# A change to a kernel

A Trainium2 kernel in Tile. Each change is traced through the code before it is run; then its result is given, and at the end why.

## The inputs

From the reference program:

~~~python
D_MODEL = 2048
BATCH = 1
SEQ = 256
DEPTH = 1
N_MEM = 256
EPS = 1e-5
D_MIX = D_MODEL
D_A = D_MIX // 2
D_B = D_MIX - D_A
CHUNK = 128
A_GROUPS = 8
A_GROUP_DIM = D_A // A_GROUPS
HEAD_DIM = 64
B_Q_HEADS = D_B // HEAD_DIM
B_KV_HEADS = 2
B_GROUP = B_Q_HEADS // B_KV_HEADS
WINDOW = 128
BLOCK = 128
X_HEADS = 4
X_HEAD_DIM = D_MODEL // X_HEADS
D_FF = 5632
IN_COLS = 2 * D_A + D_B + 2 * B_KV_HEADS * HEAD_DIM
NEG = -1e30
kernel_name = "hybrid_sgu_swa_sink_macaron_layer"
_drawn_inputs = setup_inputs
def setup_inputs(seed: int = 0) -> dict:
    key = jax.random.key(seed)
    ks = jax.random.split(key, 32)
    L, D, F = DEPTH, D_MODEL, D_FF
    def nrm(k, shape, scale):
        return jax.random.normal(k, shape, dtype=jnp.float32) * scale
    def gain(k, shape):
        return 1.0 + 0.05 * jax.random.normal(k, shape, dtype=jnp.float32)
    return {
        "x": nrm(ks[0], (BATCH, SEQ, D), 1.0),
        "mem": nrm(ks[1], (BATCH, N_MEM, D), 1.0),
        "g_ffn1": gain(ks[2], (L, D)),
        "w1_gate": nrm(ks[3], (L, D, F), D ** -0.5),
        "w1_up": nrm(ks[4], (L, D, F), D ** -0.5),
        "w1_down": nrm(ks[5], (L, F, D), F ** -0.5),
        "g_mix": gain(ks[6], (L, D)),
        "w_in": nrm(ks[7], (L, D, IN_COLS), D ** -0.5),
        "g_v": gain(ks[8], (L, D_A)),
        "w_s": nrm(ks[9], (L, A_GROUPS, CHUNK, CHUNK), 0.5 * CHUNK ** -0.5),
        "b_s": 1.0 + 0.1 * jax.random.normal(ks[10], (L, A_GROUPS, CHUNK), dtype=jnp.float32),
        "sinks": nrm(ks[11], (L, B_Q_HEADS), 0.5),
        "g_a_out": gain(ks[12], (L, D_A)),
        "g_b_out": gain(ks[13], (L, D_B)),
        "w_out": nrm(ks[14], (L, D_MIX, D), D_MIX ** -0.5),
        "g_x": gain(ks[15], (L, D)),
        "g_mem": gain(ks[16], (L, D)),
        "w_xq": nrm(ks[17], (L, D, D), D ** -0.5),
        "w_xkv": nrm(ks[18], (L, D, 2 * D), D ** -0.5),
        "w_xo": nrm(ks[19], (L, D, D), D ** -0.5),
        "g_ffn2": gain(ks[20], (L, D)),
        "w2_gate": nrm(ks[21], (L, D, F), D ** -0.5),
        "w2_up": nrm(ks[22], (L, D, F), D ** -0.5),
        "w2_down": nrm(ks[23], (L, F, D), F ** -0.5),
        "g_final": gain(ks[24], (D,)),
    }
def setup_inputs(seed=0):
    import zlib
    import numpy as np
    out = dict(_drawn_inputs(seed))
    spreads = {}
    factors = {'g_v': 7.448, 'sinks': 4.316, 'g_x': 8.0, 'g_mem': 8.0, 'g_ffn2': 3.952}
    for name, (base, spread) in spreads.items():
        noise = np.random.default_rng([zlib.crc32(name.encode()), seed]).standard_normal(out[name].shape)
        drawn = base * np.exp(spread * noise) if base else spread * noise
        out[name] = __import__('jax').numpy.asarray(drawn.astype(out[name].dtype))
    for name, factor in factors.items():
        out[name] = (out[name] * factor).astype(out[name].dtype)
    return out
~~~

## The kernel

This version passes the check below.

~~~python
from contextlib import ExitStack
import concourse.bass as bass
import concourse.tile as tile
from concourse import mybir
from concourse.masks import make_identity
from concourse._compat import with_exitstack
F32 = mybir.dt.float32
F32R = mybir.dt.float32r
AF = mybir.ActivationFunctionType
ALU = mybir.AluOpType
AX = mybir.AxisListType
P = 128
T = 256
TB = 2
D = 2048
DA = 1024
EPS = 1e-5
WARM = 12
NEG = -1e30
NG = D // 512
G_FFN1, G_MIX, G_X, G_MEM, G_FFN2, G_Y, B_S = 0, 16, 32, 48, 64, 80, 96
N_SMALL = 104
@with_exitstack
def layer_kernel(
    ctx: ExitStack,
    tc: tile.TileContext,
    x: bass.AP,
    xT: bass.AP,
    mem: bass.AP,
    memT: bass.AP,
    small: bass.AP,
    rows: bass.AP,
    sinks: bass.AP,
    wsT: bass.AP,
    w1_gu: bass.AP,
    w1_down: bass.AP,
    w_in: bass.AP,
    w_in_kv: bass.AP,
    w_out: bass.AP,
    w_xq: bass.AP,
    w_xkv: bass.AP,
    w_xo: bass.AP,
    w2_gu: bass.AP,
    w2_down: bass.AP,
    out: bass.AP,
):
    nc = tc.nc
    ctx.enter_context(tc.manual_schedule(engines={mybir.EngineType.PE}))
    const = ctx.enter_context(tc.tile_pool(name="const", bufs=1))
    stream = ctx.enter_context(tc.tile_pool(name="stream", bufs=2))
    fp = ctx.enter_context(tc.tile_pool(name="fp", bufs=14))
    mid = ctx.enter_context(tc.tile_pool(name="mid", bufs=12))
    tmp = ctx.enter_context(tc.tile_pool(name="tmp", bufs=7))
    tiny = ctx.enter_context(tc.tile_pool(name="tiny", bufs=4))
    acc = ctx.enter_context(tc.tile_pool(name="acc", bufs=4, space=bass.MemoryType.PSUM))
    trp = ctx.enter_context(tc.tile_pool(name="trp", bufs=4, space=bass.MemoryType.PSUM))
    uid = [0]
    def nm(s):
        uid[0] += 1
        return f"{s}_{uid[0]}"
    def m4(s):
        return mid.tile([P, 1024], F32, tag="m4", name=nm(s))
    def s2(s):
        return tmp.tile([P, 512], F32, tag="s2", name=nm(s))
    def bank(s):
        return trp.tile([P, 512], F32, tag="tr", name=nm(s))
    sm = const.tile([P, N_SMALL], F32, name="sm")
    nc.scalar.dma_start(sm, small)
    raw0 = s2("n0r").rearrange("p (k t) -> p k t", k=2)
    nc.scalar.dma_start(raw0, xT[:T, :].rearrange("(k p) t -> p k t", p=P))
    ones = const.tile([P, P], F32, name="ones")
    nc.vector.memset(ones, 1.0)
    def silu_table():
        t = tiny.tile([P, 1], F32, tag="warmed", name=nm("warmed"))
        return nc.scalar.activation(t, ones[:, :1], AF.Silu)
    silu_table()
    wps = bank("warm")
    for i in range(WARM):
        nc.tensor.matmul(wps[:, :P], ones, ones, start=True, stop=True)
    ident = const.tile([P, P], F32, name="ident")
    make_identity(nc, ident)
    snk = const.tile([P, 16], F32, name="snk")
    nc.gpsimd.dma_start(snk, sinks.to_broadcast([P, 16]))
    mhalf = const.tile([P, 2], F32, name="mhalf")
    nc.gpsimd.memset(mhalf, -0.5)
    band = const.tile([P, 256], F32, name="band")
    nc.gpsimd.memset(band, 0.0)
    nc.gpsimd.affine_select(
        out=band[:, :P], in_=band[:, :P], compare_op=ALU.is_gt, fill=NEG,
        base=0, pattern=[[1, P]], channel_multiplier=-1,
    )
    nc.gpsimd.affine_select(
        out=band[:, P:], in_=band[:, P:], compare_op=ALU.is_ge, fill=NEG,
        base=0, pattern=[[-1, P]], channel_multiplier=1,
    )
    h = const.tile([P, TB, D], F32, name="h")
    last_mean = [None]
    def rstd_of(parts, n, width, nt=TB):
        ss = tiny.tile([P, nt], F32, tag="ss", name=nm("ss"))
        if n > 1:
            nc.vector.tensor_reduce(out=ss, in_=parts, axis=AX.X, op=ALU.add)
        else:
            ss = parts.rearrange("p t n -> p (t n)")
        ms = tiny.tile([P, nt], F32, tag="ms", name=nm("ms"))
        last_mean[0] = nc.vector.tensor_scalar(ms, ss, 1.0 / width, EPS, op0=ALU.mult, op1=ALU.add)
        rs = tiny.tile([P, nt], F32, tag="rs", name=nm("rs"), bufs=8)
        nc.gpsimd.tensor_tensor(rs, ms, mhalf[:, :nt], ALU.pow)
        return rs
    def square_into(parts_ap, src, width):
        junk = s2("junk")
        nc.scalar.activation(junk[:, :width], src, AF.Square, accum_out=parts_ap)
    def split_scaled(hi, lo, src, g):
        nc.scalar.activation(hi, src, AF.Copy, scale=g)
        nc.vector.scalar_tensor_tensor(
            out=lo, in0=src, scalar=g, in1=hi.bitcast(F32), op0=ALU.mult, op1=ALU.subtract
        )
    def split(hi, lo, src):
        nc.scalar.copy(hi, src)
        nc.vector.tensor_tensor(lo, src, hi.bitcast(F32), ALU.subtract)
    def products(o, passes):
        for i, (a, b) in enumerate(passes):
            nc.tensor.matmul(o, a, b, start=i == 0, stop=i == len(passes) - 1)
    BASE = {
        "N": ("A11", "A21", "A12", "A22"),
        "C": ("A11", "A12", "A21", "A22"),
        "S": ("A21", "A11", "A22", "A12"),
    }
    SUMS = {"N": (), "C": ("S3", "S5"), "S": ("S3", "S1", "S2", "S4")}
    shared = []
    def form(s):
        return [fp.tile([P, 4, P], F32R, tag=t, name=nm(s + t)) for t in ("fh", "fl")]
    class Pair:
        def __init__(self, s, kind, base=None):
            self.kind = kind
            self.base = base or form(s)
            if kind == "S":
                self.sums = form(s)
            elif kind == "C":
                if not shared:
                    shared.append(form(s))
                    self.sums = [t[:, :2, :] for t in shared[0]]
                else:
                    self.sums = [t[:, 2:, :] for t in shared.pop()]
        def __getitem__(self, name):
            names, part = BASE[self.kind], self.base
            if name not in names:
                names, part = SUMS[self.kind], self.sums
            i = names.index(name)
            return part[0][:, i, :], part[1][:, i, :]
    def fill(s, p, raw):
        f = s2(s + "f").rearrange("p (k t) -> p k t", k=4)
        if p.kind == "C":
            f = f[:, :2, :]
            nc.vector.tensor_tensor(f, raw[:, 0:2, :], raw[:, 2:4, :], ALU.subtract)
        elif p.kind == "S":
            nc.vector.tensor_tensor(
                f[:, 0:2, :], raw[:, 0:1, :].to_broadcast([P, 2, P]), raw[:, 1:3, :], ALU.subtract
            )
        split(p.base[0], p.base[1], raw)
        if p.kind == "S":
            nc.vector.tensor_tensor(f[:, 2, :], raw[:, 1, :], f[:, 1, :], ALU.subtract)
            nc.vector.tensor_tensor(f[:, 3, :], raw[:, 3, :], f[:, 2, :], ALU.subtract)
        if p.kind != "N":
            split(p.sums[0], p.sums[1], f)
    def laid(kind, k, tb):
        return BASE[kind].index(f"A{tb + 1}{k + 1}")
    def transposed(s, kind, src):
        ps = bank(s).rearrange("p (k t) -> p k t", k=4)
        for k in range(2):
            for tb in range(TB):
                nc.tensor.transpose(ps[:, laid(kind, k, tb), :], src(tb, k), ident)
        return ps
    def row_tile(kind, v, k):
        return v[:, k::2, :] if kind == "C" else v[:, 2 * k:2 * k + 2, :]
    def pair_from_rows(s, kind, src, gcol):
        ps = transposed(s, kind, src)
        p = Pair(s, kind)
        if kind != "N":
            raw = s2(s + "r").rearrange("p (k t) -> p k t", k=4)
        for k in range(2):
            g = sm[:, gcol + k:gcol + k + 1]
            if kind == "N":
                hi, lo = [row_tile("N", t, k) for t in p.base]
                split_scaled(hi, lo, row_tile("N", ps, k), g)
            else:
                nc.scalar.activation(row_tile(kind, raw, k), row_tile(kind, ps, k), AF.Copy, scale=g)
        if kind != "N":
            fill(s, p, raw)
        return p
    def pair_from_dram(s, srcT, i, gcol, base=None, raw=None):
        if raw is None:
            raw = s2(s + "r").rearrange("p (k t) -> p k t", k=2)
            nc.sync.dma_start(raw, srcT[i * T:(i + 1) * T, :].rearrange("(k p) t -> p k t", p=P))
        p = Pair(s, "N", base)
        for k in range(2):
            c = gcol + 2 * i + k
            hi, lo = [row_tile("N", t, k) for t in p.base]
            split_scaled(hi, lo, raw[:, k, :].rearrange("p (b t) -> p b t", b=2), sm[:, c:c + 1])
        return p
    def pair_normalized(s, kind, srcT, i, gcol, by_token):
        raw = s2(s + "r").rearrange("p (k t) -> p k t", k=4)
        src = srcT[i * T:(i + 1) * T, :].rearrange("(k p) t -> p k t", p=P)
        for tb in range(TB):
            a, b = laid(kind, 0, tb), laid(kind, 1, tb)
            nc.gpsimd.dma_start(raw[:, a:b + 1:b - a, :], src[:, :, tb * P:(tb + 1) * P])
        turned = 1 if kind == "S" else 0
        for k in range(2):
            c = gcol + 2 * i + k
            o = row_tile(kind, raw, k)
            nc.vector.scalar_tensor_tensor(
                out=o, in0=o, scalar=sm[:, c:c + 1], in1=by_token[:, turned:turned + 2, :],
                op0=ALU.mult, op1=ALU.mult,
            )
        p = Pair(s, kind)
        fill(s, p, raw)
        return p
    SLOT = {"B12": 0, "B11": 1, "B22": 2, "B21": 3}
    PRODUCTS = {
        "N": (
            ("P2", ("A11", "B11"), ("A12", "B21")),
            ("Q3", ("A11", "B12"), ("A12", "B22")),
            ("R", ("A21", "B12"), ("A22", "B22")),
            ("Q4", ("A21", "B11"), ("A22", "B21")),
        ),
        "C": (
            ("P2", ("A11", "B11"), ("A12", "B21")),
            ("Q5", ("A21", "B12"), ("A22", "B22")),
            ("Q3", ("S3", "B12"), ("S5", "B22")),
            ("Q4", ("A21", "B11"), ("A22", "B21")),
        ),
        "S": (
            ("P1", ("A11", "B11")),
            ("P2", ("A12", "B21")),
            ("Q3", ("S4", "B22")),
            ("Q5", ("S1", "T1")),
            ("Q7", ("S3", "T3")),
            ("Q6", ("S2", "T2")),
            ("Q4", ("A22", "T4")),
        ),
    }
    def load(s, w, kind, pieces):
        raw = stream.tile([P, 4, 512], F32, tag="raw", name=nm(s + "w"), bufs=3)
        wh = stream.tile([P, 4, 512], F32R, tag="wh", name=nm(s + "wh"))
        wl = stream.tile([P, 4, 512], F32R, tag="wl", name=nm(s + "wl"))
        b = {name: (wh[:, i, :], wl[:, i, :]) for name, i in SLOT.items()}
        if kind == "S":
            t = stream.tile([P, 3, 512], F32, tag="t", name=nm(s + "t"))
            th = stream.tile([P, 3, 512], F32R, tag="th", name=nm(s + "th"), bufs=1)
            tl = stream.tile([P, 3, 512], F32R, tag="tl", name=nm(s + "tl"), bufs=1)
            nc.sync.dma_start(raw[:, 0, :], w[:, 1, :])
            nc.sync.dma_start(t[:, 0, :], w[:, 2, :])
            nc.sync.dma_start(raw[:, 1:, :], w[:, 1:, :])
            nc.gpsimd.dma_start(raw[:, 0, :], w[:, 0, :], accum_op=ALU.add)
            nc.gpsimd.dma_start(t[:, 0, :], w[:, 0, :], accum_op=ALU.add)
            split(wh, wl, raw)
            nc.vector.tensor_tensor(t[:, 1, :], raw[:, 0, :], raw[:, 2, :], ALU.add)
            nc.vector.tensor_tensor(t[:, 2, :], t[:, 1, :], raw[:, 3, :], ALU.add)
            split(th, tl, t)
            b["T1"] = b.pop("B12")
            for i, name in enumerate(("T3", "T2", "T4")):
                b[name] = th[:, i, :], tl[:, i, :]
        elif pieces:
            for i in pieces:
                nc.sync.dma_start(raw[:, i, :], w[:, i, :])
                split(wh[:, i, :], wl[:, i, :], raw[:, i, :])
        else:
            nc.sync.dma_start(raw, w)
            split(wh, wl, raw)
        return b
    chunks_done = {}
    class Unit:
        def __init__(self, s, kinds, late=("P1", "Q6", "Q7", "R"), alone=(), sparse=False):
            self.s = s
            self.late = late if "S" in kinds else ()
            self.kinds = kinds
            self.left = {}
            for kind in kinds:
                for name, *terms in PRODUCTS[kind]:
                    self.left[name] = self.left.get(name, 0) + 3 * len(terms)
            self.alone = alone
            self.sparse = sparse
            self.begun = set()
            self.banks = {}
        def __getitem__(self, name):
            return self.banks[name]
        def multiply(self, kind, p, b, by_bank):
            steps, behind = [], []
            for name, *terms in PRODUCTS[kind]:
                if name not in self.banks:
                    pool, tag = (trp, "tr") if name in self.late else (acc, "acc")
                    self.banks[name] = pool.tile([P, 512], F32, tag=tag, name=nm(self.s + name))
                for an, bn in terms:
                    (ah, al), (bh, bl) = p[an], b[bn]
                    steps += [(name, ah, bh), (name, al, bh)]
                    last = steps if by_bank or (kind == "S" and bn[0] == "B") else behind
                    last.append((name, ah, bl))
            for n, (name, x, y) in enumerate(steps + behind):
                self.left[name] -= 1
                nc.tensor.matmul(
                    self.banks[name], x, y, start=name not in self.begun, stop=self.left[name] == 0
                )
                self.begun.add(name)
                if n % 6 == 5:
                    side_step()
            chunks_done[self.s] = chunks_done.get(self.s, 0) + 1
    side = []
    now = [0]
    held = [False]
    def side_add(gen):
        side.append([now[0], gen])
    def side_run(item):
        try:
            item[0] = now[0] + next(item[1])
        except StopIteration:
            side.remove(item)
    tight = [False]
    piece = [0]
    def side_step():
        now[0] += 1
        if not held[0] and not (tight[0] and now[0] < piece[0] + 3):
            for item in side:
                if item[0] <= now[0]:
                    piece[0] = now[0]
                    side_run(item)
                    return
    def until(done):
        while not done():
            side_run(side[0])
    def have(pairs, i):
        until(lambda: pairs[i] is not None)
        return pairs[i]
    pending = []
    later = []
    def flush():
        while pending:
            u, i, p, b, post = pending.pop(0)
            if u.late and all(name in u.left for name in u.late):
                held[0] = u.kinds.index("S") <= i <= u.kinds.rindex("S")
            held[0] = held[0] or i in u.alone
            tight[0] = u.sparse and u.kinds.index("S") <= i <= u.kinds.rindex("S")
            u.multiply(u.kinds[i], p(), b, i in (0, len(u.kinds) - 1))
            held[0] = False
            if post is not None:
                with tc.high_priority():
                    post()
    emptied = []
    def push(u, i, w, p, post=None, pieces=None):
        with ExitStack() as order:
            if emptied:
                order.enter_context(tc.issue_after(emptied.pop().ins))
            b = load(u.s, w, u.kinds[i], pieces)
        flush()
        pending.append((u, i, p, b, post))
        for n, f in [x for x in later if x[0] == 0]:
            f()
        later[:] = [(n - 1, f) for n, f in later if n]
    BLOCKS = (("P2", 0, 0), ("Q3", 0, 1), ("R", 1, 1), ("Q4", 1, 0))
    def unit(s, w, cb, pairs, beside=None):
        u = Unit(s, "N" * 8)
        for i in range(8):
            if beside is not None:
                beside(i)
            push(u, i, w[i, cb], lambda i=i: have(pairs, i))
        flush()
        return {(tb, j): u[name] for name, tb, j in BLOCKS}
    def narrow_unit(s, w, pairs):
        ps = [acc.tile([P, 512], F32, tag="acc", name=nm(s)) for _ in range(TB)]
        for c in range(2):
            raw = stream.tile([P, 8, 256], F32, tag="raw", name=nm(s + "w"), bufs=3)
            wh = stream.tile([P, 8, 256], F32R, tag="wh", name=nm(s + "wh"))
            wl = stream.tile([P, 8, 256], F32R, tag="wl", name=nm(s + "wl"))
            nc.sync.dma_start(raw, w[c, 0])
            split(wh, wl, raw)
            for k in range(8):
                p = have(pairs, (c * 8 + k) // 2)
                side_step()
                for tb in range(TB):
                    hi, lo = p[f"A{tb + 1}{k % 2 + 1}"]
                    for i, (x, y) in enumerate(((hi, wh), (lo, wh), (hi, wl))):
                        nc.tensor.matmul(
                            ps[tb][:, :256], x, y[:, k, :],
                            start=c + k + i == 0, stop=c == 1 and k == 7 and i == 2,
                        )
        return ps
    KINDS = "CCSCSCSC"
    KINDS_O = "NNNSNSSN"
    HALVES_O = ("NNNNNNSN", "NNNSNSNN")
    LATE_O = ("P1", "Q5", "Q6", "Q7")
    KINDS_D = "NNNNSNSN" + "NNSNSNN" + "NNSNSNN"
    def seven_early(u, got):
        for name in ("p1", "v", "z"):
            got[name] = s2(u.s + name)
        nc.scalar.copy(got["p1"], u["P1"])
        nc.vector.tensor_tensor(got["v"], u["Q6"], got["p1"], ALU.subtract)
        nc.vector.tensor_tensor(got["z"], u["Q7"], got["v"], ALU.add)
    def seven_late(u, got, dst):
        p1, v, z = got["p1"], got["v"], got["z"]
        nc.vector.tensor_tensor(dst(0, 0), u["P2"], p1, ALU.add)
        nc.vector.tensor_tensor(dst(1, 1), u["Q5"], z, ALU.add)
        nc.vector.tensor_tensor(v, u["Q5"], v, ALU.add)
        nc.vector.tensor_tensor(dst(0, 1), u["Q3"], v, ALU.add)
        nc.vector.tensor_tensor(dst(1, 0), u["Q4"], z, ALU.subtract)
    def seven_unit(s, w, cb, pairs, dst):
        u = Unit(s, KINDS, sparse=True)
        got = {}
        for i in range(8):
            push(
                u, i, w[i, cb], lambda i=i: have(pairs, i),
                lambda i=i: seven_early(u, got) if i == 6 else seven_late(u, got, dst) if i == 7 else None,
            )
        flush()
    def adds(s, c, j0, on_block=None):
        def hb(tb, j):
            return h[:, tb, (j0 + j) * 512:(j0 + j + 1) * 512]
        def add(into, src, tb, j, op=ALU.add):
            nc.vector.scalar_tensor_tensor(
                out=into, in0=src, scalar=c, in1=hb(tb, j), op0=ALU.mult, op1=op
            )
        def early(u):
            p1, v, z = s2(s + "p1"), s2(s + "v"), s2(s + "z")
            nc.scalar.activation(p1, u["P1"], AF.Copy, scale=c)
            nc.vector.scalar_tensor_tensor(
                out=v, in0=u["Q6"], scalar=c, in1=p1, op0=ALU.mult, op1=ALU.subtract
            )
            nc.vector.scalar_tensor_tensor(
                out=z, in0=u["Q7"], scalar=c, in1=v, op0=ALU.mult, op1=ALU.add
            )
            for j, tb in ((1, 0), (1, 1)):
                add(hb(tb, j), u["Q5"], tb, j)
            def rest():
                nc.vector.tensor_tensor(hb(0, 0), hb(0, 0), p1, ALU.add)
                nc.vector.tensor_tensor(hb(0, 1), hb(0, 1), v, ALU.add)
                nc.vector.tensor_tensor(hb(1, 1), hb(1, 1), z, ALU.add)
                nc.vector.tensor_tensor(hb(1, 0), hb(1, 0), z, ALU.subtract)
            if on_block is None:
                later.append((2, rest))
            else:
                later.append((0, rest))
        def late(u):
            for name, tb, j in BLOCKS:
                add(hb(tb, j), u[name], tb, j)
                if on_block is not None:
                    on_block(j0 + j, tb)
        return early, late
    def added_unit(s, w, cb, pairs, on_block):
        kinds = HALVES_O[cb]
        u = Unit(s, kinds, LATE_O)
        early, end = adds(s, 1.0, 2 * cb, on_block)
        last = len(kinds) - 1
        for i in range(len(kinds)):
            push(
                u, i, w[i, cb],
                lambda i=i: (have(pairs, 7 if i == kinds.index("S") else i), pairs[i])[1],
                lambda i=i: early(u) if i == kinds.rindex("S") else end(u) if i == last else None,
            )
    def ffn(s, get, rs, wgu, wd, on_block, first=None):
        acts = [None] * 22
        pairs = [None] * 22
        def rows_done(c, rows_):
            a = m4(s + "a").rearrange("p (q k t) -> p q k t", q=2, k=4)
            def work():
                for q in range(2):
                    yield 6 if q == 0 else 1
                    ps = transposed(
                        s + "a", KINDS_D[2 * c + q],
                        lambda tb, k: rows_[tb][:, (2 * q + k) * P:(2 * q + k + 1) * P],
                    )
                    nc.scalar.copy(a[:, q], ps)
                    acts[2 * c + q] = a[:, q]
            side_add(work())
        def gated(up, sg, r, tb):
            last = nc.scalar.activation(
                sg[1], sg[0], AF.Silu, scale=1.0 if r is None else r[:, tb:tb + 1]
            )
            if r is None:
                nc.vector.tensor_tensor(sg[1], up, sg[1], ALU.mult)
            else:
                nc.vector.scalar_tensor_tensor(
                    out=sg[1], in0=up, scalar=r[:, tb:tb + 1], in1=sg[1], op0=ALU.mult, op1=ALU.mult
                )
            return last
        def inner(i):
            if pairs[i] is None:
                raw = have(acts, i)
                pairs[i] = Pair(s + "a", KINDS_D[i])
                fill(s + "a", pairs[i], raw)
        def gu_unit(c):
            got = {}
            def late(u):
                r = rs()
                c22 = s2(s + "u")
                at = {(0, 0): got["p1"], (1, 1): c22, (0, 1): got["v"], (1, 0): got["z"]}
                seven_late(u, got, lambda tb, j: at[tb, j])
                gated(at[0, 1], (at[0, 0], at[0, 0]), r, 0)
                gated(c22, (at[1, 0], at[1, 0]), r, 1)
                rows_done(c, (at[0, 0], at[1, 0]))
            u = Unit(s + "g", KINDS)
            for i in range(8):
                if c == 10 and i > 1:
                    inner(i - 2)
                push(
                    u, i, wgu[i, c], lambda i=i: get(i),
                    lambda i=i: seven_early(u, got) if i == 6 else late(u) if i == 7 else None,
                )
        def plain_gu_unit(c):
            pairs_, prep, rs0 = first
            u = Unit(s + "g", "N" * 8, alone=(7,))
            def late():
                r = rs0()
                sg = [s2(s + "sg") for _ in range(TB)]
                for tb, (g, up) in enumerate((("P2", "Q3"), ("Q4", "R"))):
                    last = gated(u[up], (u[g], sg[tb]), r, tb)
                emptied.append(last)
                rows_done(c, sg)
            for i in range(8):
                prep(8 * c + i)
                push(
                    u, i, wgu[i, c], lambda i=i: have(pairs_, i), late if i == 7 else None,
                    pieces=(1, 3, 0, 2) if c + i == 0 else None,
                )
        for c in range(11):
            if first is not None and c == 0:
                plain_gu_unit(c)
            else:
                gu_unit(c)
        spans = ((0, 8), (8, 15), (15, 22))
        turns = [[i for q in parts for i in range(*spans[q])] for parts in ((0,), (0, 1), (1, 2), (2,))]
        seq = [i for t in turns for i in t]
        at = 0
        for n, idx in enumerate(turns):
            half = n % 2
            kinds = "".join(KINDS_D[i] for i in idx)
            u = Unit(s + "d", kinds)
            early, late = adds(s + "d", 0.5, 2 * half, on_block if n > 1 else None)
            for q, i in enumerate(idx):
                for ahead in seq[at:at + 7]:
                    inner(ahead)
                at += 1
                push(
                    u, q, wd[i, half], lambda i=i: pairs[i],
                    lambda q=q, u=u, early=early, late=late, kinds=kinds:
                        early(u) if q == kinds.rindex("S") else late(u) if q == len(kinds) - 1 else None,
                )
        flush()
    def next_norm(s, gcol, kinds="NNNNNNNN"):
        mixed = "S" in kinds
        parts = tiny.tile([P, TB, NG], F32, tag="parts", name=nm("parts"))
        pairs = [None] * 8
        done = [0] * NG
        st = {}
        def on_block(j, tb):
            square_into(parts[:, tb, j:j + 1], h[:, tb, j * 512:(j + 1) * 512], 512)
            done[j] += 1
            if not mixed:
                if done[j] == TB:
                    make(j, lambda tb, c: h[:, tb, c:c + P])
            elif j < 2:
                if done[0] + done[1] == 2 * TB:
                    st["est"] = rstd_of(parts[:, :, :2], 2, 1024)
                    for i in range(2):
                        scaled(i)
            elif done[j] == TB:
                scaled(j)
        def scaled(j):
            r = m4(s + "s").rearrange("p (b c) -> p b c", b=TB)
            for tb in range(TB):
                nc.scalar.activation(
                    r[:, tb], h[:, tb, j * 512:(j + 1) * 512], AF.Copy, scale=st["est"][:, tb:tb + 1]
                )
            make(j, lambda tb, c: r[:, tb, c - j * 512:c - j * 512 + P])
        def make(j, src):
            def work():
                for i in (2 * j, 2 * j + 1):
                    yield 4 if i % 2 == 0 and mixed else 1
                    pairs[i] = pair_from_rows(
                        s, kinds[i], lambda tb, k: src(tb, (2 * i + k) * P), gcol + 2 * i
                    )
            side_add(work())
        def rs():
            if "rs" not in st:
                st["rs"] = rstd_left(parts, st["est"]) if mixed else rstd_of(parts, NG, D)
            return st["rs"]
        return pairs, on_block, rs
    def rstd_left(parts, est):
        ss = tiny.tile([P, TB], F32, tag="ss", name=nm("ss"))
        nc.vector.tensor_reduce(out=ss, in_=parts, axis=AX.X, op=ALU.add)
        ms = tiny.tile([P, TB], F32, tag="ms", name=nm("ms"))
        nc.vector.tensor_scalar(ms, ss, 1.0 / D, EPS, op0=ALU.mult, op1=ALU.add)
        nc.vector.tensor_tensor(ms, ms, est, ALU.mult)
        nc.vector.tensor_tensor(ms, ms, est, ALU.mult)
        rs = tiny.tile([P, TB], F32, tag="rs", name=nm("rs"), bufs=8)
        nc.gpsimd.tensor_tensor(rs, ms, mhalf, ALU.pow)
        return rs
    n0 = []
    n1 = [None] * 8
    parts1 = tiny.tile([P, TB, NG], F32, tag="parts", name=nm("parts"))
    rs1 = []
    quad = []
    def prep1(i):
        if i % 2 == 0:
            quad[:] = [
                mid.tile([P, 2, 4, P], F32R, tag="m4", name=nm("n0" + t)) for t in ("h", "l")
            ]
        n0.append(pair_from_dram(
            "n0", xT, i, G_FFN1, [t[:, i % 2] for t in quad], raw=raw0 if i == 0 else None
        ))
        if i in (2, 3):
            for j in (2 * i - 4, 2 * i - 3):
                hj = h[:, :, j * 512:(j + 1) * 512]
                nc.sync.dma_start(hj, x[:, j * 512:(j + 1) * 512].rearrange("(b p) d -> p b d", p=P))
                for tb in range(TB):
                    square_into(parts1[:, tb, j:j + 1], hj[:, tb, :], 512)
        if i == 4:
            rs1.append(rstd_of(parts1, NG, D))
        if i >= 4:
            j = i - 4
            r = m4("n1s").rearrange("p (b c) -> p b c", b=TB)
            for tb in range(TB):
                nc.scalar.activation(
                    r[:, tb], h[:, tb, j * 512:(j + 1) * 512], AF.Copy, scale=rs1[0][:, tb:tb + 1]
                )
            def work():
                for q in range(2):
                    yield 3 if q == 0 else 1
                    n1[2 * j + q] = pair_from_rows(
                        "n1", KINDS[2 * j + q],
                        lambda tb, k: r[:, tb, (2 * q + k) * P:(2 * q + k + 1) * P],
                        G_FFN1 + 4 * j + 2 * q,
                    )
            side_add(work())
    n2, on2, rs2_ = next_norm("n2", G_MIX)
    ffn(
        "f1", lambda i: have(n1, i), lambda: None, w1_gu, w1_down, on2,
        first=(n0, prep1, lambda: rs1[0]),
    )
    mT = []
    partsm = tiny.tile([P, TB, NG], F32, tag="parts", name=nm("parts"))
    def mem_squares(j):
        for tb in range(TB):
            mr = s2("mr")
            nc.gpsimd.dma_start(mr, mem[tb * P:(tb + 1) * P, j * 512:(j + 1) * 512])
            square_into(partsm[:, tb, j:j + 1], mr, 512)
    qs = [m4("qs") for _ in range(TB)]
    qT = [None] * 2
    pq = unit("q", w_in, 2, n2, lambda i: mem_squares(i // 2) if i % 2 else None)
    rs2 = rs2_()
    with tc.high_priority():
        for name, tb, j in BLOCKS:
            nc.scalar.activation(
                qs[tb][:, j * 512:(j + 1) * 512], pq[tb, j], AF.Copy, scale=rs2[:, tb:tb + 1]
            )
    def queries():
        for j in range(2):
            qt = m4("qT").rearrange("p (c t) -> p c t", c=4)
            for c in range(0, 4, 2):
                yield 1 if j or c else 3
                pt = bank("qTp")
                for i in range(2):
                    for tb in range(TB):
                        col = (j * 4 + c + i) * P
                        nc.tensor.transpose(
                            pt[:, (i * TB + tb) * P:(i * TB + tb + 1) * P],
                            qs[tb][:, col:col + P], ident,
                        )
                nc.scalar.copy(qt[:, c:c + 2, :], pt.rearrange("p (c t) -> p c t", c=2))
            qT[j] = qt
    side_add(queries())
    rsm = rstd_of(partsm, NG, D)
    by_token = const.tile([P, 3, P], F32, name="by_token")
    def spread():
        dg = s2("dg")[:, :T].rearrange("p (b t) -> p b t", b=TB)
        for tb in range(TB):
            nc.vector.tensor_scalar_mul(dg[:, tb, :], ident, rsm[:, tb:tb + 1])
        yield 4
        ps = bank("by_token")[:, :T]
        for tb in range(TB):
            nc.tensor.matmul(ps[:, tb * P:(tb + 1) * P], ones, dg[:, tb, :], start=True, stop=True)
        nc.scalar.copy(by_token[:, :2, :].rearrange("p b t -> p (b t)"), ps)
        nc.scalar.copy(by_token[:, 2, :], ps[:, :P])
    side_add(spread())
    pkv = narrow_unit("kv", w_in_kv, n2)
    kd, vv = [], []
    kv_rows = m4("kv")
    kT = kv_rows[:, :512].rearrange("p (g t) -> p g t", g=2)
    for tb in range(TB):
        k2 = s2("kd")[:, :256].rearrange("p (g a d) -> p g a d", g=2, a=2)
        src = pkv[tb][:, :P].rearrange("p (g d) -> p g d", g=2)
        for dup in range(2):
            nc.vector.tensor_scalar_mul(k2[:, :, dup, :], src, rs2[:, tb:tb + 1])
        v2 = kv_rows[:, 512 + tb * P:512 + (tb + 1) * P]
        nc.vector.tensor_scalar_mul(v2, pkv[tb][:, P:256], rs2[:, tb:tb + 1])
        kd.append(k2)
        vv.append(v2)
    def keys():
        yield 3
        pk = bank("kTp")
        for g in range(2):
            for tb in range(TB):
                nc.tensor.transpose(
                    pk[:, (g * TB + tb) * P:(g * TB + tb + 1) * P],
                    kd[tb][:, g, :, :].rearrange("p a d -> p (a d)"), ident,
                )
        nc.vector.tensor_copy(kT.rearrange("p g t -> p (g t)"), pk)
    side_add(keys())
    yb = [m4("yb") for _ in range(TB)]
    partsb = tiny.tile([P, TB, 2], F32, tag="partsb", name="partsb")
    attended = []
    def attend(lane):
        yield 6 + 3 * lane
        until(lambda: qT[1] is not None)
        for n in range(TB):
            half = lane
            ns = n + 1
            per = 4 // ns
            span = P * ns
            po = bank("wop")
            den = tiny.tile([P, 8], F32, tag="den", name=nm("den"))
            esk = tiny.tile([P, 8], F32, tag="esk", name=nm("esk"))
            for q0 in [b + par for par in range(2) for b in range(0, 8, 2 * per)]:
                hs = slice(q0, q0 + 2 * per - 1, 2)
                ps = bank("sc")
                pv = ps.rearrange("p (a s) -> p a s", a=per)
                for a in range(per):
                    hd = half * 8 + q0 + 2 * a
                    r = (hd % 2) * 64
                    nc.tensor.matmul(
                        pv[:, a, :],
                        qT[hd // 8][r:r + 64, (hd // 2) % 4, n * P:(n + 1) * P],
                        kT[r:r + 64, hd // 8, T - span if n else 0:T if n else P],
                        start=True, stop=True,
                    )
                sc = s2("scs")
                sv = sc.rearrange("p (a s) -> p a s", a=per)
                bnd = band[:, 256 - span:].unsqueeze(1).to_broadcast([P, per, span])
                nc.vector.scalar_tensor_tensor(
                    out=sv, in0=pv, scalar=0.125, in1=bnd, op0=ALU.mult, op1=ALU.add
                )
                mx = tiny.tile([P, 4], F32, tag="mx", name=nm("mx"))
                nc.vector.tensor_reduce(out=mx[:, :per], in_=sv, axis=AX.X, op=ALU.max)
                sk = snk[:, half * 8 + q0:half * 8 + q0 + 2 * per - 1:2]
                nc.vector.tensor_tensor(mx[:, :per], mx[:, :per], sk, ALU.max)
                nc.vector.tensor_tensor(esk[:, hs], sk, mx[:, :per], ALU.subtract)
                nmx = tiny.tile([P, 4], F32, tag="nmx", name=nm("nmx"))
                nc.vector.tensor_scalar_mul(nmx[:, :per], mx[:, :per], -1.0)
                for a in range(per):
                    nc.scalar.activation(
                        sv[:, a, :], sv[:, a, :], AF.Exp, bias=nmx[:, a:a + 1],
                        accum_out=den[:, q0 + 2 * a:q0 + 2 * a + 1],
                    )
                yield 8
                pt = bank("pT")
                for a in range(per):
                    for b in range(ns):
                        at = (a * ns + b) * P
                        nc.tensor.transpose(
                            pt[:, at:at + P], sv[:, a, b * P:(b + 1) * P], ident
                        )
                pts = s2("pTs")
                nc.vector.tensor_copy(pts, pt)
                yield 5
                for a in range(per):
                    for b in range(ns):
                        at = (a * ns + b) * P
                        nc.tensor.matmul(
                            po[:, (q0 + 2 * a) * 64:(q0 + 2 * a + 1) * 64],
                            pts[:, at:at + P],
                            vv[b][:, half * 64:(half + 1) * 64],
                            start=b == 0, stop=b == ns - 1,
                        )
            nc.scalar.activation(esk, esk, AF.Exp)
            nc.vector.tensor_tensor(den, den, esk, ALU.add)
            nc.vector.reciprocal(den, den)
            ybh = yb[n][:, half * 512:(half + 1) * 512]
            nc.vector.tensor_tensor(
                ybh.rearrange("p (a d) -> p a d", a=8),
                po.rearrange("p (a d) -> p a d", a=8),
                den.unsqueeze(2).to_broadcast([P, 8, 64]),
                ALU.mult,
            )
            square_into(partsb[:, n, half:half + 1], ybh, 512)
            attended.append(n)
    for lane in range(2):
        side_add(attend(lane))
    wst = m4("wst")
    nc.gpsimd.dma_start(wst, wsT)
    wsv = wst.rearrange("p (g t) -> p g t", g=8)
    nc.gpsimd.affine_select(
        out=wsv, in_=wsv, compare_op=ALU.is_ge, fill=0.0,
        base=0, pattern=[[0, 8], [1, P]], channel_multiplier=-1,
    )
    gv = m4("gv")
    nc.gpsimd.dma_start(gv, rows[0:1, :DA].to_broadcast([P, DA]))
    v = [m4("v") for _ in range(TB)]
    partsv = tiny.tile([P, TB, 2], F32, tag="partsv", name="partsv")
    pv_ = unit("v", w_in, 1, n2)
    with tc.high_priority():
        for name, tb, j in BLOCKS:
            vb = v[tb][:, j * 512:(j + 1) * 512]
            nc.scalar.activation(vb, pv_[tb, j], AF.Gelu, scale=rs2[:, tb:tb + 1])
            square_into(partsv[:, tb, j:j + 1], vb, 512)
    rsv = rstd_of(partsv, 2, DA)
    for tb in range(TB):
        nc.vector.scalar_tensor_tensor(
            out=v[tb], in0=v[tb], scalar=rsv[:, tb:tb + 1], in1=gv, op0=ALU.mult, op1=ALU.mult
        )
    ya = [m4("u") for _ in range(TB)]
    partsa = tiny.tile([P, TB, 2], F32, tag="partsa", name="partsa")
    ny = [None] * 8
    pu = unit("u", w_in, 0, n2, lambda i: mT.append(pair_normalized("mT", KINDS[i], memT, i, G_MEM, by_token)))
    with tc.high_priority():
        for name, tb, j in BLOCKS:
            nc.scalar.activation(
                ya[tb][:, j * 512:(j + 1) * 512], pu[tb, j], AF.Gelu, scale=rs2[:, tb:tb + 1]
            )
    YFORMS = (2, 3, 5, 7, 8, 10, 12, 13)
    def y_pairs(s, rows_, parts, gcol, k0):
        rs = rstd_of(parts, 2, DA)
        for tb in range(TB):
            nc.vector.tensor_scalar_mul(rows_[tb], rows_[tb], rs[:, tb:tb + 1])
        for i in range(4):
            yield 6 if i == 0 else 1
            while chunks_done.get("mk0", 0) + chunks_done.get("mk1", 0) < YFORMS[k0 + i]:
                yield 2
            ny[k0 + i] = pair_from_rows(
                s, KINDS_O[k0 + i],
                lambda tb, k: rows_[tb][:, (2 * i + k) * P:(2 * i + k + 1) * P],
                gcol + 2 * i,
            )
    def gate():
        for name, tb, j in BLOCKS:
            yield 1
            psv = bank("sv")
            ub = ya[tb][:, j * 512:(j + 1) * 512]
            for i in range(4):
                g = j * 4 + i
                nc.tensor.matmul(
                    psv[:, i * P:(i + 1) * P], wsv[:, g, :], v[tb][:, g * P:(g + 1) * P],
                    start=True, stop=True,
                )
            for i in range(4):
                g = j * 4 + i
                blk = ub[:, i * P:(i + 1) * P]
                nc.vector.scalar_tensor_tensor(
                    out=blk, in0=psv[:, i * P:(i + 1) * P], scalar=sm[:, B_S + g:B_S + g + 1],
                    in1=blk, op0=ALU.add, op1=ALU.mult,
                )
            square_into(partsa[:, tb, j:j + 1], ub, 512)
        yield 7
        yield from y_pairs("ya", ya, partsa, G_Y, 0)
        while len(attended) < 2 * TB:
            yield 2
        yield from y_pairs("yb", yb, partsb, G_Y + 8, 4)
    side_add(gate())
    mv = [m4("mv") for _ in range(4)]
    pv_ = unit("mv0", w_xkv, 2, mT)
    with tc.high_priority():
        for name, tb, j in BLOCKS:
            nc.scalar.copy(mv[j][:, tb * 512:(tb + 1) * 512], pv_[tb, j])
    until(lambda: len(attended) == 2 * TB)
    seven_unit("mv1", w_xkv, 3, mT, lambda tb, j: mv[2 + j][:, tb * 512:(tb + 1) * 512])
    def m4r(s):
        return mid.tile([P, 1024], F32R, tag="m4", name=nm(s))
    def split4(s, src):
        hi, lo = m4r(s), m4r(s)
        split(hi, lo, src)
        return hi, lo
    def rows_scaled(s, ps, rs):
        out_ = [[s2(s) for _ in range(TB)] for _ in range(2)]
        with tc.high_priority():
            for name, tb, j in BLOCKS:
                nc.scalar.activation(out_[j][tb], ps[tb, j], AF.Copy, scale=rs[:, tb:tb + 1])
        return out_
    mk = [None] * 4
    def memory_keys(hd, rows_):
        flat = m4("mkT")
        dst = flat.rearrange("p (k t) -> p k t", k=4)
        for half in range(2):
            yield 1 if half else 4
            pv = bank("mkTp").rearrange("p (k t) -> p k t", k=2)
            for i in range(2):
                for tb in range(TB):
                    c = (2 * half + i) * P
                    nc.tensor.transpose(pv[:, i, tb * P:(tb + 1) * P], rows_[tb][:, c:c + P], ident)
            nc.vector.tensor_copy(dst[:, 2 * half:2 * half + 2, :], pv)
        mk[hd] = flat
    for cb in range(2):
        kr = [[s2("mk") for _ in range(TB)] for _ in range(2)]
        if cb == 0:
            seven_unit("mk0", w_xkv, 0, mT, lambda tb, j: kr[j][tb])
        else:
            pk = unit("mk1", w_xkv, 1, mT)
            with tc.high_priority():
                for name, tb, j in BLOCKS:
                    nc.scalar.copy(kr[j][tb], pk[tb, j])
        for j in range(2):
            side_add(memory_keys(2 * cb + j, kr[j]))
    n3, on3, rs3_ = next_norm("n3", G_X)
    for cb in range(2):
        added_unit("wo", w_out, cb, ny, on3)
    flush()
    XS = float(512 ** -0.5)
    xo = [None] * 8
    def attend_memory(hd, rows_):
        qh, ql = [m4r("xqT").rearrange("p (k t) -> p k t", k=4) for _ in range(2)]
        for half in range(2):
            yield 2 if half == 0 else 1
            pv = bank("xqTp").rearrange("p (k t) -> p k t", k=2)
            for i in range(2):
                for tb in range(TB):
                    c = (2 * half + i) * P
                    nc.tensor.transpose(pv[:, i, tb * P:(tb + 1) * P], rows_[tb][:, c:c + P], ident)
            split(qh[:, 2 * half:2 * half + 2, :], ql[:, 2 * half:2 * half + 2, :], pv)
        until(lambda: mk[hd] is not None)
        kh, kl = [t.rearrange("p (k m) -> p k m", k=4) for t in split4("mkh", mk[hd])]
        yield 4
        ps = bank("xs")
        pv = ps.rearrange("p (b m) -> p b m", b=2)
        for tb in range(TB):
            passes = [(q[:, k, tb * P:(tb + 1) * P], m[:, k, :])
                      for k in range(4) for q, m in ((qh, kh), (qh, kl), (ql, kh))]
            products(pv[:, tb, :], passes)
        mx = tiny.tile([P, TB], F32, tag="xmx", name=nm("xmx"))
        nc.vector.tensor_reduce(out=mx, in_=pv, axis=AX.X, op=ALU.max)
        nc.vector.tensor_scalar_mul(mx, mx, -XS)
        pr = s2("pr").rearrange("p (b m) -> p b m", b=2)
        den = tiny.tile([P, TB], F32, tag="xden", name=nm("xden"))
        for tb in range(TB):
            nc.scalar.activation(
                pr[:, tb, :], pv[:, tb, :], AF.Exp, bias=mx[:, tb:tb + 1], scale=XS,
                accum_out=den[:, tb:tb + 1],
            )
        nc.vector.reciprocal(den, den)
        for tb in range(TB):
            nc.vector.tensor_scalar_mul(pr[:, tb, :], pr[:, tb, :], den[:, tb:tb + 1])
        vh, vl = [t.rearrange("p (b c) -> p b c", b=2) for t in split4("mvh", mv[hd])]
        yield 5
        ptv = bank("xpT").rearrange("p (b t) -> p b t", b=2)
        for b in range(2):
            for tb in range(TB):
                nc.tensor.transpose(
                    ptv[:, b, tb * P:(tb + 1) * P], pr[:, tb, b * P:(b + 1) * P], ident
                )
        ph, pl = [
            tmp.tile([P, 512], F32R, tag="s2", name=nm("xpTs")).rearrange("p (b t) -> p b t", b=2)
            for _ in range(2)
        ]
        split(ph, pl, ptv)
        yield 4
        for half in range(2):
            pv = bank("xo").rearrange("p (k t) -> p k t", k=2)
            for i in range(2):
                dt_ = 2 * half + i
                passes = [(m[:, b, dt_ * P:(dt_ + 1) * P], p[:, b, :])
                          for b in range(2) for m, p in ((vh, ph), (vh, pl), (vl, ph))]
                products(pv[:, i, :], passes)
            i = 2 * hd + half
            kind = KINDS_O[i]
            p = Pair("xo", kind)
            if kind == "N":
                split(p.base[0].rearrange("p k t -> p (k t)"),
                      p.base[1].rearrange("p k t -> p (k t)"),
                      pv.rearrange("p k t -> p (k t)"))
            else:
                raw = s2("xor").rearrange("p (k t) -> p k t", k=4)
                for k in range(2):
                    for tb in range(TB):
                        nc.scalar.copy(raw[:, laid(kind, k, tb), :], pv[:, k, tb * P:(tb + 1) * P])
                fill("xo", p, raw)
            xo[i] = p
            yield 1
    for cb in range(2):
        both = rows_scaled("xq", unit("xq", w_xq, cb, n3), rs3_())
        for j in range(2):
            side_add(attend_memory(2 * cb + j, both[j]))
    n4, on4, rs4_ = next_norm("n4", G_FFN2, KINDS)
    for cb in range(2):
        added_unit("xo", w_xo, cb, xo, on4)
    tc.keep_in_program_order(silu_table())
    flush()
    gf = []
    for j in range(2):
        g = m4("gf")
        nc.gpsimd.dma_start(g, rows[1:2, j * 1024:(j + 1) * 1024].to_broadcast([P, 1024]))
        gf.append(g)
    partsf = [tiny.tile([P, NG], F32, tag="partsf", name=nm("partsf")) for _ in range(TB)]
    hg = [[m4("hg") for _ in range(2)] for _ in range(TB)]
    def on_final(j, tb):
        square_into(partsf[tb][:, j:j + 1], h[:, tb, j * 512:(j + 1) * 512], 512)
        if j < 2:
            scaled_by_gain(tb, j)
    def scaled_by_gain(tb, j):
        half = slice((j % 2) * 512, (j % 2 + 1) * 512)
        nc.vector.tensor_tensor(
            hg[tb][j // 2][:, half], h[:, tb, j * 512:(j + 1) * 512], gf[j // 2][:, half], ALU.mult
        )
    ffn("f2", lambda i: have(n4, i), rs4_, w2_gu, w2_down, on_final)
    rsf = [rstd_of(partsf[tb].rearrange("p (t n) -> p t n", t=1), NG, D, 1) for tb in range(TB)]
    for tb in range(TB):
        for j in range(2, NG):
            scaled_by_gain(tb, j)
    for tb in range(TB):
        rows_ = slice(tb * P, (tb + 1) * P)
        o = hg[tb][0]
        with tc.issue_after(last_mean[0].ins):
            nc.vector.tensor_scalar_mul(o, o, rsf[tb])
        nc.sync.dma_start(out[rows_, :1024], o)
        for half in range(2):
            o = hg[tb][1][:, half * 512:(half + 1) * 512]
            if half:
                nc.vector.tensor_scalar_mul(o, o, rsf[tb])
                nc.sync.dma_start(out[rows_, (2 + half) * 512:(3 + half) * 512], o)
            else:
                nc.scalar.activation(o, o, AF.Copy, scale=rsf[tb])
                nc.scalar.dma_start(out[rows_, (2 + half) * 512:(3 + half) * 512], o)
def kernel(**inputs):
    import numpy as np
    import concourse.bacc as bacc
    from concourse.bass_utils import run_bass_kernel_spmd
    a = {k: np.asarray(v) for k, v in inputs.items()}
    def cols(g):
        return g.reshape(-1, P).T
    x = a["x"].reshape(T, D)
    mem = a["mem"].reshape(T, D)
    g_y = np.concatenate([a["g_a_out"][0], a["g_b_out"][0]])
    small = np.concatenate(
        [cols(a["g_ffn1"][0]), cols(a["g_mix"][0]), cols(a["g_x"][0]), cols(a["g_mem"][0]),
         cols(a["g_ffn2"][0]), cols(g_y), a["b_s"][0].T], axis=1,
    )
    rows = np.zeros((2, D), a["g_final"].dtype)
    rows[0, :DA] = a["g_v"][0]
    rows[1] = a["g_final"]
    arrays = {
        "x": x,
        "xT": x.T,
        "mem": mem,
        "memT": mem.T,
        "small": small,
        "rows": rows,
        "sinks": a["sinks"].reshape(1, 16),
        "wsT": a["w_s"][0].transpose(2, 0, 1).reshape(P, 8 * P),
    }
    def chunks(w, ncol):
        kt = 2048 // ncol
        r, c = w.shape
        return w.reshape(r // (kt * P), kt, P, c // ncol, ncol).transpose(0, 3, 2, 1, 4)
    def quads(w1, w2):
        r, c = w1.shape
        v = np.stack([w1, w2]).reshape(2, r // T, 2, P, c // 512, 512)
        v = v.transpose(1, 4, 3, 2, 0, 5)[:, :, :, :, ::-1]
        return v.reshape(r // T, c // 512, P, 4, 512)
    def halves(w):
        r, c = w.shape
        v = w.reshape(r, c // 1024, 2, 512)
        return quads(v[:, :, 0].reshape(r, c // 2), v[:, :, 1].reshape(r, c // 2))
    for f in ("w1", "w2"):
        arrays[f + "_gu"] = quads(a[f + "_gate"][0], a[f + "_up"][0])
        arrays[f + "_down"] = halves(a[f + "_down"][0])
        if f == "w1":
            arrays["w_in"] = halves(a["w_in"][0][:, :3 * DA])
            arrays["w_in_kv"] = chunks(a["w_in"][0][:, 3 * DA:], 256)
            for w in ("w_out", "w_xq", "w_xkv", "w_xo"):
                arrays[w] = halves(a[w][0])
    arrays = {f"in_{k}": np.ascontiguousarray(v) for k, v in arrays.items()}
    nc = bacc.Bacc(
        "TRN2", target_bir_lowering=False, num_devices=1, dynamic_dma_scratch_size=2048
    )
    args = [
        nc.dram_tensor(k, v.shape, mybir.dt.from_np(v.dtype), kind="ExternalInput").ap()
        for k, v in arrays.items()
    ]
    args.append(nc.dram_tensor("out", (T, D), F32, kind="ExternalOutput").ap())
    with tile.TileContext(nc) as tc:
        layer_kernel(tc, *args)
    r = run_bass_kernel_spmd(nc, [arrays], core_ids=[0])
    return r.results[0]["out"].reshape(1, T, D)
~~~

## The check

Each version is built for the chip and then run in the instruction-level simulator with its race detector on. The run must end, and the outputs must be finite and agree with the reference within bounds. A version can fail by a data race, a semaphore race, a deadlock, NaN or inf, wrong values, a read of memory that it has not written, or a refusal by the build. The simulator fills memory that was never written with NaN and refuses most reads of bytes that still belong to an earlier tile. Tile gives a tile its slot at its first write; tiles of one tag take their slots in the order in which the code first writes them, while other ready work may be reordered; a deadlock over slots is found when the kernel is built.

## Change 1, to the kernel above

~~~diff
--- before.py
+++ after.py
@@ -382,11 +382,12 @@
                             start=c + k + i == 0, stop=c == 1 and k == 7 and i == 2,
                         )
         return ps
-    KINDS = "CCSCSCSC"
+    KINDS = "SCSCSCSC"
+    KINDS_M = "CCSCSCSC"
     KINDS_O = "NNNSNSSN"
     HALVES_O = ("NNNNNNSN", "NNNSNSNN")
     LATE_O = ("P1", "Q5", "Q6", "Q7")
-    KINDS_D = "NNNNSNSN" + "NNSNSNN" + "NNSNSNN"
+    KINDS_D = "NNSNSNSN" + "NSNSNSN" + "NNSNSNN"
     def seven_early(u, got):
         for name in ("p1", "v", "z"):
             got[name] = s2(u.s + name)
@@ -401,7 +402,7 @@
         nc.vector.tensor_tensor(dst(0, 1), u["Q3"], v, ALU.add)
         nc.vector.tensor_tensor(dst(1, 0), u["Q4"], z, ALU.subtract)
     def seven_unit(s, w, cb, pairs, dst):
-        u = Unit(s, KINDS, sparse=True)
+        u = Unit(s, KINDS_M, sparse=True)
         got = {}
         for i in range(8):
             push(
@@ -806,7 +807,7 @@
     ya = [m4("u") for _ in range(TB)]
     partsa = tiny.tile([P, TB, 2], F32, tag="partsa", name="partsa")
     ny = [None] * 8
-    pu = unit("u", w_in, 0, n2, lambda i: mT.append(pair_normalized("mT", KINDS[i], memT, i, G_MEM, by_token)))
+    pu = unit("u", w_in, 0, n2, lambda i: mT.append(pair_normalized("mT", KINDS_M[i], memT, i, G_MEM, by_token)))
     with tc.high_priority():
         for name, tb, j in BLOCKS:
             nc.scalar.activation(
~~~

### Trace

1. Hunks.
- Hunk 1: `KINDS` goes from "CCSCSCSC" to "SCSCSCSC"; `KINDS_M` keeps the old string; `KINDS_D` gains S at indices 2, 9 and 11 and loses it at 10 (S now at 2, 4, 6, 9, 11, 13, 17, 19). It touches pool `fp` (tags `fh`, `fl`, `bufs=14`), the `tr` banks P1/Q6/Q7/R, and stream tags `t`, `th`, `tl`.
- Hunk 2: `seven_unit` uses `KINDS_M`.
- Hunk 3: the `mT` pairs use `KINDS_M[i]`.

2. Hunks 2 and 3. `KINDS_M` equals the old `KINDS`, and `seven_unit` serves only `mv1` and `mk0`, both on `mT`. Pair kinds and unit kinds match, so the memory path is as before.

3. Remaining users of `KINDS`: `gu_unit`, `n1` in `prep1`, and `next_norm("n4", G_FFN2, KINDS)`. Each builds pair i with `kinds[i]` and multiplies it with `u.kinds[i]`; names such as S1 and S4 resolve. The last S is still i = 6, so `seven_early` at i == 6 follows the final writes of P1, Q6, Q7. `start=name not in self.begun` puts start on each bank's first matmul. With i = 0 `by_bank` is true, which only reorders steps.

4. Do the `n1` and `n4` sets still fit 14 slots? `form` takes one `fh` and one `fl`. An S pair takes two forms; two C pairs share one sum form through `shared`.
- Old: 8 base + 3 S + 5 C, giving 3 shared forms; 14 for a set that opens with `shared` empty. The odd fifth C leaves a half form: `n1` opens it, `mT` consumes it (13), and `n4` again takes 14.
- New: 8 + 4 + 2 = 14 for `n1` and `n4`, with `shared` left empty.

5. What does `mT` take now? `shared` is empty at its start, so i = 0 opens a form, 1 pops, 3 opens, 5 pops, 7 opens: 8 + 3 + 3 = 14, one more than before. All of it is read until unit `mk1`, `unit("mk1", w_xkv, 1, mT)`.
During unit `u`, `beside(i)` writes `mT[i]` while `n2` (8 N forms) is released pair by pair. Cumulative `mT` forms: 2, 3, 5, 6, 8, 10, 12, 14. Before `mT[7]` is written, `n2` pairs 0..5 are multiplied in program order, while pair 6 is still `pending`. Form 13 of `mT` reuses the slot of `n2[6]`, and form 14 that of `n2[7]`.

6. Does form 14 close a cycle? In `Pair.__init__` base comes first; the sums form of `mT[7]` is first written by `split(p.sums[0], p.sums[1], f)`: `nc.scalar.copy` and a vector subtract. The slot frees after the matmuls of `u` chunk 7. These need `load` for i = 7, whose `split(wh, wl, raw)` is traced after `beside(7)` but under other tags (`wh`, `wl`, `raw`). Only PE is under `manual_schedule`, so ACT and DVE may run that split first. No PE instruction reads `mT[7]` before `mv0`. No cycle here.

7. The `ny` pairs are written while `mT` fills the pool. `YFORMS = (2, 3, 5, 7, 8, 10, 12, 13)` gates on chunks done in `mk0` plus `mk1`. `mk0` has 8 chunks, so `ny[0]` is traced after two chunks of `mk0`, when every `mT` form is still to be read by `mk1`. Old count: `mT` 13 new forms plus the half form inherited from `n1`, also live: 14 as well. So the pool is equally full in both versions; step 5's "one more" is one more allocation, not one more live form.

8. With 14 live, how can `ny[0]` be written during `mk0`? `mk1` is an N unit and reads only base forms; sum forms free as `mk0` passes them. Thresholds against releases:
- New: form {0,1} frees after 2 chunks, S2 after 3, S4 after 5, {3,5} after 6, S6 after 7, {7} after 8.
- Old: the inherited form {0} after 1, S2 after 3, {1,3} after 4, S4 after 5, S6 after 7, {5,7} after 8.
Demand with `KINDS_O` "NNNSNSSN": 1 form at 2, 2 at 3, 3 at 5, 5 at 7, 6 at 8, 8 at 10, 10 at 12, 11 at 13. New supply: 1, 2, 3, 5, 6, then one base per `mk1` chunk: 8, 10, 11. Supply meets demand exactly at every threshold.

9. Down projection. `inner(0..8)` runs during `gu_unit(10)`; `inner(i - 2)` at push i covers 0..5. Demand 1, 2, 4, 5, 7, 8. At `inner(i - 2)` chunks 0..i-2 are traced, freeing S0 (2), C1 (1), S2 (2), C3 (2), S4 (2), C5 (1): 2, 3, 5, 7, 9, 10. Enough.

10. Turn 1 reads pairs 0..14; `seq[at:at + 7]` looks ahead. Pairs 0..7 hold 11 forms, live into turn 1. `seq` is 0..7, 0..14, 8..21, 15..21. At `at` = 10 (q = 2) the window reaches pair 8; at q = 3 pair 9; pair 8+k at q = k+2, with chunks 0..k traced. Demand: 12, 14, 15, 17, 18, 20, 21. Freed: 1, 2, 4, 5, 7, 8, 10. Net peaks at 12. Pairs 8..14 hold 10 forms. In turn 2, pair 15+k arrives at q = k+1 with k chunks traced: demand 11, 12, 14, 15, 17; freed 0, 1, 3, 4, 6. Net 11. Fits.

11. Banks and `held`. Down units have kinds starting with N and ending with N, and each contains S; `early` fires at `rindex("S")`. In `gu_unit`, `held` now spans 0..6, so P1, Q6, Q7 take three `tr` banks from chunk 0; one stays for side work forced by `have`. Its `acc` banks remain P2, Q3, Q5, Q4. In `f1`, for c = 1 the previous unit is N, already evacuated by `late`. For later c, P1/Q6/Q7 were read at i == 6. `rows_done` work runs only in chunk 7 of the next unit, holding the `s2` tiles `p1`, `z` of unit c while unit c+1's `seven_early` writes three more, then `c22`: 6 of 7. In `f1`, `fill` for `n1` and in unit 10 `inner` add `r`/`f` tiles; `inner(0..5)` needs only early acts, one `f` at a time: 2 + 1, then 6. Side steps in chunk 7 (6+6 steps after `yield 6` ages) number two: the first primes the generator and sets a delay of 6, which the second does not reach. The work slips a unit further, so `p1`, `z` pairs pile up: 2 per unit, retired only by later transposes. One generator needs three runs; two steps per unit cannot keep pace.

12. Forecast. By a few units the `s2` tag exceeds 7 live tiles whose release needs PE transposes traced after matmuls that wait on `seven_early`, which needs a new `s2` slot. PE order is fixed, so the slots deadlock, and the build finds it. Numerical drift from more S products would come later.

Verdict before the run: it deadlocks (chance of passing: 10 in 100).

### Result

The version deadlocked.

~~~text
DeadlockException: Deadlock detected!
Tile n4fh_1903_10724 (needed by I-10733, InstTensorCopy from kernel.py::118) is waiting for a slot of tag 'fh' of pool 'fp' (bufs=14); all of that tag's slots are held by mTfh_1201_6782, n4fh_1788_10234, n4fh_1790_10236, n4fh_1795_10260, n4fh_1800_10282, n4fh_1802_10284, n4fh_1807_10308, n4fh_1809_10310, n4fh_1879_10642, n4fh_1881_10644, n4fh_1886_10668, n4fh_1891_10690, n4fh_1893_10692, n4fh_1901_10722.
Tile f2gwh_1923_10860 (needed by I-10863, InstTensorCopy from kernel.py::118) is waiting for a slot of tag 'wh' of pool 'stream' (bufs=2); all of that tag's slots are held by f2gwh_1914_10792, f2gwh_1917_10819.
Tile f2gth_1932_10896 (needed by I-10907, InstTensorCopy from kernel.py::118) is waiting for a slot of tag 'th' of pool 'stream' (bufs=1); all of that tag's slots are held by f2gth_1920_10822.
Tile f2gw_1949_10986 (needed by I-10992, InstDMACopy from kernel.py::250) is waiting for a slot of tag 'raw' of pool 'stream' (bufs=3); all of that tag's slots are held by f2gw_1922_10859, f2gw_1928_10892, f2gw_1939_10952.
Tile f2gt_1963_11069 (needed by I-11073, InstDMACopy from kernel.py::251) is waiting for a slot of tag 't' of pool 'stream' (bufs=2); all of that tag's slots are held by f2gt_1931_10895, f2gt_1952_10989.
If the tiles on a line above must be live at the same time, raise bufs= for their tag or give some of them another tag.
  line 1073, in kernel: with tile.TileContext(nc) as tc:
~~~

## Trying a fix

The first line of the message lists fourteen `fh` holders: thirteen forms of `n4` and `mTfh_1201_6782`. `n4fh_1903_10724` waits. `KINDS_M` has five C pairs, so `mT[7]` opens a sum form and leaves its second half in `shared`. The new `KINDS` starts with S, and `n4[1]` pops that half. `n4[3]` opens a form, `n4[5]` pops it and `n4[7]` opens another. Thus `n4` needs 8 base, 4 S and 2 new C forms, plus the `mT` form: 15 live against `bufs=14`. `1901` and `1903` are the base and sum of `n4[7]`. The `wh`, `th`, `raw` and `t` lines are loads queued behind it. The change of `KINDS` makes `n1` use up its halves, which shifts the parity. A repair must drop the leftover half before any `n4` pair is built; `mT` and the intended kinds can stay.

~~~diff
--- before.py
+++ after.py
@@ -974,4 +974,5 @@
         for j in range(2):
             side_add(attend_memory(2 * cb + j, both[j]))
+    shared.clear()
     n4, on4, rs4_ = next_norm("n4", G_FFN2, KINDS)
     for cb in range(2):
~~~

With `shared` empty, `n4[1]` opens and `n4[3]` pops, `n4[5]` opens and `n4[7]` pops: exactly 14 forms, and the `mT` form frees after its own last use. The form for `n4[1]` now comes earlier, while `xo` pairs drain: cumulative demand 2, 4, 6, 7 meets four free slots plus those freed by the first chunks. The tight `s2` count in `f2` resembles that of `f1`, which the message does not show stuck. Numerical bounds with more S products are the remaining risk. Chance of passing: 77 in 100.

The patched version passed the check.

The run confirms that dropping the leftover half lets `n4` fit, with every new kind kept; the patched version was not run on a chip. The patch cures the fault for the check and gives up only the half shared between `mT` and `n4`.

In the cause, "`n4[5]` pops it and `n4[7]` opens another" is false: pair 7 pops and pair 5 opens, so `1901` and `1903` belong to `n4[5]`. The forecast's "`n4[5]` opens and `n4[7]` pops" is likewise reversed.

## Why change 1 failed

The rule comes from the message: tiles of one tag that are live together must fit `bufs`. In the passing kernel all three sets had five C pairs, so `n1` left a half, `mT` consumed it, and `n4` began with `shared` empty. `BLOCKS` completes j = 3 before j = 2, so pairs 6 and 7 of `n4` are built before 4 and 5.

On a chip. The build stops while the instructions are being ordered, so no program exists and nothing reaches a chip.

The trace in hindsight. The predicted cause was wrong: step 12 blamed `s2`; the message names `fh`.
- Step 1: "loses it at 10". `KINDS_D` also loses 12 and gains 13.
- Step 2: "the memory path is as before". `mT` now starts with `shared` empty and leaves a half form behind.
- Step 4: "14 for `n1` and `n4`". This fails for `n4`, which inherits the half that step 5 saw open ("7 opens").
- Step 5: "2, 3, 5, 6, 8, 10". True: 2, 3, 5, 7, 9, 10. "All of it is read until unit `mk1`" is false, as is step 7's "every `mT` form is still to be read by `mk1`": `mk1` reads base forms only.
- Step 8: "{7} after 8". In the failing version `n4[1]` reuses it, so it lives until `gu_unit(10)` of `f2`, and the supply is one short from threshold 8 on: 5, 7, 9, 10.
- Step 9: "`inner(0..8)` runs during `gu_unit(10)`". Only 0..5 do. In the failing version the forms freed would be 2, 4, 6, 7, 9, 11, since `n4[1]` holds the inherited form and `n4[5]` an unshared one.
- Step 11: "`held` now spans 0..6". It needs `R` in `u.left`, which S and C lack, so it stays false. "`rows_done` work runs only in chunk 7" falls with it, and so does the pile-up of `p1` and `z`. "number two": 24 matmuls give four.

The patched version keeps these kinds and has no `s2` deadlock.

To carry over. When a change alters the kind strings of sets that share leftover builder state such as `shared`, carry that state through every set in program order. Count an inherited tile among the live slots of the set that reuses it.
